# A change to a kernel

A Trainium2 kernel in Tile. Each change is traced through the code before it is run; then its result is given, and at the end why.

## The inputs

From the reference program:

~~~python
D_MODEL = 1024
BATCH = 1
SEQ = 512
DEPTH = 1
ROPE_THETA = 500000.0
NORM_EPS = 1e-6
MLA_HEADS = 8
MLA_NOPE = 64
MLA_ROPE = 32
MLA_V = 64
KV_LORA = 4 * MLA_V
Q_LORA = 3 * KV_LORA
ATTN_Q_BLOCK = 128
MOBA_HEADS = 8
MOBA_HD = 64
MOBA_ROT = MOBA_HD // 4
MOBA_BLOCK = 256
MOBA_TOPK = 3
MOBA_Q_CHUNK = 32
N_GROUPS = 4
EXPERTS_PER_GROUP = 8
N_EXPERTS = N_GROUPS * EXPERTS_PER_GROUP
EXPERT_TOPK = 2
EXPERT_FF = 256
EXPERT_BLOCK = 256
IN_SPLITS = (Q_LORA, KV_LORA, MLA_ROPE,
             MOBA_HEADS * MOBA_HD, MOBA_HEADS * MOBA_HD, MOBA_HEADS * MOBA_HD,
             D_MODEL, D_MODEL)
IN_WIDTH = sum(IN_SPLITS)
kernel_name = 'hybrid_mla_moba_hmoe_block'
_drawn_inputs = setup_inputs
def setup_inputs(seed: int = 0) -> dict:
    key = jax.random.key(seed)
    ks = jax.random.split(key, 20)
    f32 = jnp.float32
    L = DEPTH
    def dense(k, shape, fan_in):
        return jax.random.normal(k, shape, f32) * fan_in ** -0.5
    def gain(k, shape):
        return 1.0 + 0.02 * jax.random.normal(k, shape, f32)
    return {
        'x': jax.random.normal(ks[0], (BATCH, SEQ, D_MODEL), f32),
        'attn_norm': gain(ks[1], (L, D_MODEL)),
        'w_in': dense(ks[2], (L, D_MODEL, IN_WIDTH), D_MODEL),
        'q_norm': gain(ks[3], (L, Q_LORA)),
        'w_uq': dense(ks[4], (L, Q_LORA, MLA_HEADS * (MLA_NOPE + MLA_ROPE)), Q_LORA),
        'kv_norm': gain(ks[5], (L, KV_LORA)),
        'w_ukv': dense(ks[6], (L, KV_LORA, MLA_HEADS * (MLA_NOPE + MLA_V)), KV_LORA),
        'w_o_mla': dense(ks[7], (L, MLA_HEADS * MLA_V, D_MODEL), MLA_HEADS * MLA_V),
        'w_o_moba': dense(ks[8], (L, MOBA_HEADS * MOBA_HD, D_MODEL), MOBA_HEADS * MOBA_HD),
        'w_out': dense(ks[9], (L, D_MODEL, D_MODEL), D_MODEL),
        'ffn_norm': gain(ks[10], (L, D_MODEL)),
        'w_router_group': dense(ks[11], (L, D_MODEL, N_GROUPS), D_MODEL),
        'b_router_group': 0.01 * jax.random.normal(ks[12], (L, N_GROUPS), f32),
        'w_router_expert': dense(ks[13], (L, N_GROUPS, D_MODEL, EXPERTS_PER_GROUP), D_MODEL),
        'b_router_expert': 0.01 * jax.random.normal(ks[14], (L, N_GROUPS, EXPERTS_PER_GROUP), f32),
        'w_exp_gate': dense(ks[15], (L, N_EXPERTS, D_MODEL, EXPERT_FF), D_MODEL),
        'w_exp_up': dense(ks[16], (L, N_EXPERTS, D_MODEL, EXPERT_FF), D_MODEL),
        'w_exp_down': dense(ks[17], (L, N_EXPERTS, EXPERT_FF, D_MODEL), EXPERT_FF),
        'final_norm': gain(ks[18], (D_MODEL,)),
    }
def setup_inputs(seed=0):
    import zlib
    import numpy as np
    out = dict(_drawn_inputs(seed))
    spreads = {}
    factors = {'attn_norm': 4.088,
     'q_norm': 5.575,
     'kv_norm': 8.0,
     'b_router_group': 27.408,
     'b_router_expert': 29.28,
     'final_norm': 8.433,
     'ffn_norm': 8.0}
    for name, (base, spread) in spreads.items():
        noise = np.random.default_rng([zlib.crc32(name.encode()), seed]).standard_normal(out[name].shape)
        drawn = base * np.exp(spread * noise) if base else spread * noise
        out[name] = jnp.asarray(drawn.astype(out[name].dtype))
    for name, factor in factors.items():
        out[name] = (out[name] * factor).astype(out[name].dtype)
    return out
~~~

## The kernel

This version passes the check below. Parts that the changes do not touch are left out, as marked.

~~~python
import math
from contextlib import ExitStack
import numpy as np
import concourse.bass as bass
import concourse.tile as tile
from concourse import mybir
from concourse.masks import make_identity
F32 = mybir.dt.float32
F32R = mybir.dt.float32r
BF16 = mybir.dt.bfloat16
F16 = mybir.dt.float16
I32 = mybir.dt.int32
U32 = mybir.dt.uint32
AF = mybir.ActivationFunctionType
ALU = mybir.AluOpType
AX = mybir.AxisListType
PSUM = bass.MemoryType.PSUM
P = 128
T = 512
NT = T // P
D = 1024
KD = D // P
QL, KVL, KR = 768, 256, 32
CC = QL + KVL + KR
H = 8
EPS = 1e-6
NEG = -1e30
NE = 32
NH = 20
class Layer:
    def __init__(self, ctx, tc, io):
        self.ctx, self.tc, self.nc, self.io = ctx, tc, tc.nc, io
    def evac_split(self, hi, lo, ps):
        nc = self.nc
        nc.scalar.copy(hi, ps)
        return nc.vector.tensor_tensor(lo, ps, hi.bitcast(F32), ALU.subtract)
    def rstd(self, ss, n):
        nc = self.nc
        r = self.small.tile([P, 1], F32, name="rstd", tag="rstd", bufs=4)
        nc.gpsimd.tensor_scalar(r, ss, 1.0 / n, EPS, ALU.mult, ALU.add)
        nc.gpsimd.tensor_tensor(r, r, self.mhalf, ALU.pow)
        return r
    def load_raw(self, src, shape):
        raw = self.wp.tile([P, *shape], F32, name="wraw", tag="wraw")
        self.last_raw = self.nc.sync.dma_start(raw, src)
        return raw
    def split(self, raw, gain=None):
        nc = self.nc
        hi = self.wp.tile(list(raw.shape), F32R, name="whi", tag="whi")
        lo = self.wp.tile(list(raw.shape), F32R, name="wlo", tag="wlo")
        if gain is None:
            nc.scalar.copy(hi, raw)
            nc.vector.tensor_tensor(lo, raw, hi.bitcast(F32), ALU.subtract)
        else:
            for k in range(raw.shape[1]):
                g = gain[:, k:k + 1]
                nc.scalar.mul(hi[:, k], raw[:, k], g)
                nc.vector.scalar_tensor_tensor(lo[:, k], raw[:, k], g, hi[:, k].bitcast(F32), ALU.mult, ALU.subtract)
        return hi, lo
    def load_split(self, src, shape, gain=None):
        return self.split(self.load_raw(src, shape), gain)
    def half(self, name, dt=F32, shape=(2048,)):
        return self.big.tile([P] + list(shape), dt, name=name, tag="big")
    def ktiles(self, name, dt=F32, n=2):
        hs = [self.half(name, dt, (4, T)) for _ in range(n)]
        return hs
    def proj(self, w, groups, act_hi, act_lo, ncols, evac, gain):
        nc = self.nc
        ps = [self.acc.tile([P, 512], F32, name="pacc", tag="acc") for _ in range(NT)]
        ktot = sum(groups)
        k0 = 0
        for nk in groups:
            if self.first_w:
                hi, lo = self.first_w.pop(0)
            else:
                hi, lo = self.load_split(w(k0, nk), (nk, ncols), gain[:, k0:k0 + nk])
            for t in range(NT):
# ... lines 78 to 86 left out
    def rope(self, dst, src, cc, ss, nh, half, f):
        nc = self.nc
        r = 2 * half
        t1 = self.rw.tile([P, nh, r], F32, name="rope1", tag="rope1", bufs=1)
        t2 = self.rw.tile([P, nh, r], F32, name="rope2", tag="rope2", bufs=1)
        def mul(o, a, b):
            nc.vector.scalar_tensor_tensor(o, a, f, b.unsqueeze(1).to_broadcast([P, nh, b.shape[1]]),
                                           ALU.mult, ALU.mult)
        mul(t1, src, cc)
        mul(t2[:, :, 0:half], src[:, :, half:r], ss[:, 0:half])
        mul(t2[:, :, half:r], src[:, :, 0:half], ss[:, half:r])
        nc.vector.tensor_tensor(dst, t1, t2, ALU.add)
    def setup(self):
        nc, tc, ctx, io = self.nc, self.tc, self.ctx, self.io
        self.const = ctx.enter_context(tc.tile_pool(name="const", bufs=1, side="left"))
        self.small = ctx.enter_context(tc.tile_pool(name="small", bufs=1, side="left"))
        self.big = ctx.enter_context(tc.tile_pool(name="big", bufs=16, side="left"))
        c = self.const
        self.ident = c.tile([P, P], F32, name="ident")
        make_identity(nc, self.ident)
        self.mhalf = c.tile([P, 1], F32, name="mhalf")
        nc.gpsimd.memset(self.mhalf, -0.5)
    def load_consts(self):
        nc, io, c = self.nc, self.io, self.rw
        self.mask = c.tile([P, T], BF16, name="mask", bufs=1)
        self.after(nc.gpsimd.dma_start(self.mask, io["mask"]), self.started)
        self.rt = c.tile([P, NT, 96], F32, name="ropet", bufs=1)
        self.load_late(self.rt, io["rope"].rearrange("(t p) c -> p t c", p=P))
        self.ccA = [self.rt[:, t, 0:32] for t in range(NT)]
        self.ssA = [self.rt[:, t, 32:64] for t in range(NT)]
        self.ccB = [self.rt[:, t, 64:80] for t in range(NT)]
        self.ssB = [self.rt[:, t, 80:96] for t in range(NT)]
    def normed_T(self):
# ... lines 120 to 127 left out
        warm = self.mp.tile([P, 512], F32, name="ptr", tag="m")
        for i in range(12):
            nc.tensor.transpose(warm[:, 0:P], self.ident, self.ident)
        E = mybir.EngineType
# ... lines 132 to 156 left out
    def norm_factor(self, r, x, junk, n):
        nc = self.nc
        nc.scalar.activation(junk, x, AF.Square, accum_out=r)
        self.norm_power(r, n)
    def norm_power(self, r, n):
        nc = self.nc
        nc.gpsimd.tensor_scalar(r, r, 1.0 / n, EPS, ALU.mult, ALU.add)
        nc.gpsimd.tensor_tensor(r, r, self.mhalf, ALU.pow)
    def transpose_split(self, src, nblk, dst, k0, t):
        nc = self.nc
        g = 0
        while g < nblk:
            n = min(4 - (k0 + g) % 4, nblk - g)
            ps = self.mp.tile([P, 512], F32, name="ptr", tag="m")
# ... lines 171 to 177 left out
    def w_in_view(self, c0, nc_):
        w = self.io["w_in"][0]
        def v(k0, nk):
            return w[k0 * P:(k0 + nk) * P, c0:c0 + nc_].rearrange("(j p) f -> p j f", p=P)
        return v
    def mla_compress(self):
# ... lines 184 to 186 left out
        W = CC // 3
        for ch in range(3):
            c0 = ch * W
            def evac(t, ps, c0=c0):
                n = min(W, D - c0)
                r = self.r[:, 0, t:t + 1]
                nc.scalar.mul(craw[t // 2][:, t % 2, c0:c0 + n], ps[:, :n], r)
                if n < W:
                    self.rope(self.kr[:, t].unsqueeze(1), ps[:, n:W].unsqueeze(1), self.ccA[t], self.ssA[t], 1, 16, r)
            self.proj(self.w_in_view(c0, W), (4, 4) if ch else (2, 2, 4), *self.hT, W, evac, self.gx)
        self.cT = (self.ktiles("cThi", F32R), self.ktiles("cTlo", F32R))
        junk = self.half("junk2", F32, (2, D))
# ... lines 199 to 205 left out
        ps = self.mp.tile([P, 512], F32, name="ptr", tag="m")
# ... lines 207 to 210 left out
    def mla_qkv(self):
# ... lines 212 to 216 left out
        for ch in range(2):
            def evac(t, ps, ch=ch):
                pv = ps.rearrange("p (h c) -> p h c", c=128)
                kc = self.rw.tile([P, 4, 96], F32, name="kc", tag="rw")
                r = self.r[:, 2, t:t + 1]
                nc.vector.tensor_scalar(self.V[0][:, t, ch * 256:(ch + 1) * 256].rearrange("p (h c) -> p h c", c=64),
                                        pv[:, :, 64:128], r, None, ALU.mult)
                nc.scalar.mul(kc[:, :, 0:64], pv[:, :, 0:64], r)
                nc.gpsimd.tensor_copy(kc[:, :, 64:96], self.kr[:, t].unsqueeze(1).to_broadcast([P, 4, 32]))
                self.head_T(kc, self.kT[ch], t)
# ... lines 227 to 229 left out
        for ch in range(2):
            def evac(t, ps, ch=ch):
                pv = ps[:, :384].rearrange("p (h c) -> p h c", c=96)
                qr = self.rw.tile([P, 4, 96], F32, name="qr", tag="rw")
                r = self.r[:, 1, t:t + 1]
                nc.scalar.mul(qr[:, :, 0:64], pv[:, :, 0:64], r)
                self.rope(qr[:, :, 64:96], pv[:, :, 64:96], self.ccA[t], self.ssA[t], 4, 16, r)
                self.head_T(qr, self.qT[ch], t)
            self.proj(lambda k0, nk, ch=ch: wq[k0 * P:(k0 + nk) * P, ch * 384:(ch + 1) * 384]
                      .rearrange("(j p) f -> p j f", p=P), (3, 3), *self.cT, 384, evac, self.gc)
    def head_T(self, src, dst, t):
        nc = self.nc
        ps = self.mp.tile([P, 512], F32, name="ptr", tag="m")
        for h in range(4):
            nc.tensor.transpose(ps[0:96, h * P:(h + 1) * P], src[:, h], self.ident)
        nc.vector.tensor_copy(dst[0:96, :, t * P:(t + 1) * P],
                              ps[0:96].rearrange("p (a b) -> p a b", b=P))
    def moba_qkv(self):
# ... lines 248 to 250 left out
        for which in range(2):
            def evac(t, ps, which=which):
                pv = ps.rearrange("p (h c) -> p h c", c=64)
                qr = self.rw.tile([P, 8, 64], F32, name="qrb", tag="rw")
                r = self.r[:, 0, t:t + 1]
                nc.scalar.mul(qr[:, :, 16:64], pv[:, :, 16:64], r)
                self.rope(qr[:, :, 0:16], pv[:, :, 0:16], self.ccB[t], self.ssB[t], 8, 8, r)
                qf = qr.rearrange("p h c -> p (h c)")
                pt = self.mp.tile([P, 512], F32, name="ptr", tag="m")
                for m in range(4):
                    nc.tensor.transpose(pt[:, m * P:(m + 1) * P], qf[:, m * P:(m + 1) * P], self.ident)
                nc.vector.tensor_copy(self.QB[which][:, :, t * P:(t + 1) * P],
                                      pt.rearrange("p (a b) -> p a b", b=P))
            self.proj(self.w_in_view(CC + which * 512, 512), (4, 4), *self.hT, 512, evac, self.gx)
        def evac_v(t, ps):
            nc.scalar.mul(self.V[1][:, t, :], ps, self.r[:, 0, t:t + 1])
        self.proj(self.w_in_view(CC + 1024, 512), (4, 4), *self.hT, 512, evac_v, self.gx)
    def attention(self, br, pairs):
        nc = self.nc
        self.oT[br] = (self.half("oThi", F32R, (4, T)), self.half("oTlo", F32R, (4, T)))
        scale = (96 if br == 0 else 64) ** -0.5
        both = [self.acc.tile([P, 512], F32, name="pacc", tag="acc") for _ in range(2)] if br == 1 else None
        seen = None
        for m in pairs:
            O = self.op.tile([P, T], F32, name="O", tag="o")
            for i in range(NT):
                n = (i + 1) * P
                qs = slice(i * P, n)
                S = both or [self.mp.tile([P, 512], F32, name="S", tag="m") for _ in range(2)]
                for h in range(2):
                    if br == 0:
                        hh = 2 * m + h
                        q = self.qT[hh // 4][0:96, hh % 4, qs]
                        k = self.kT[hh // 4][0:96, hh % 4, 0:n]
                    else:
                        q = self.QB[0][64 * h:64 * h + 64, m, qs]
                        k = self.QB[1][64 * h:64 * h + 64, m, 0:n]
                    mm = nc.tensor.matmul(S[h][:, :n], q, k, start=True, stop=True)
                    if both and seen and h == 0:
                        self.after(mm, seen)
                PT = []
                for h in range(2):
                    E = self.rw.tile([P, T], F32, name="E", tag="E", bufs=4)
                    mx = self.small.tile([P, 1], F32, name="mx", tag="mx", bufs=8)
                    sm = self.small.tile([P, 1], F32, name="sm", tag="sm", bufs=8)
# ... lines 296 to 301 left out
                    pt = self.mp.tile([P, 512], F32, name="ptr", tag="m")
                    for k in range(i + 1):
                        nc.tensor.transpose(pt[:, k * P:(k + 1) * P], E[:, k * P:(k + 1) * P], self.ident)
                    ptb = self.rw.tile([P, T], F32, name="PT", tag="PT", bufs=3)
                    if h == 0:
                        nc.scalar.copy(ptb[:, :n], pt[:, :n])
                    else:
                        nc.vector.tensor_copy(ptb[:, :n], pt[:, :n])
                    PT.append(ptb)
                for k in range(i + 1):
                    for h in range(2):
                        hh = 2 * m + h
                        nc.tensor.matmul(O[64 * h:64 * h + 64, qs], self.V[br][:, k, hh * 64:(hh + 1) * 64],
                                         PT[h][:, k * P:(k + 1) * P], start=k == 0, stop=k == i)
            self.evac_split(self.oT[br][0][:, m], self.oT[br][1][:, m], O)
    def gate_T(self, c0):
        nc = self.nc
        G = self.ktiles("gate")
        for ch in range(4):
            hi, lo = self.load_split(self.w_in_view(c0 + ch * 256, 256)(0, KD), (KD, 256), self.gx)
            for dd in range(2):
                d = ch * 2 + dd
                ds = slice(dd * P, (dd + 1) * P)
                ps = self.acc.tile([P, 512], F32, name="pacc", tag="acc")
                for k in range(KD):
                    nc.tensor.matmul(ps, hi[:, k, ds], self.hT[0][k // 4][:, k % 4], start=k == 0, stop=False)
                    nc.tensor.matmul(ps, hi[:, k, ds], self.hT[1][k // 4][:, k % 4], start=False, stop=False)
                    nc.tensor.matmul(ps, lo[:, k, ds], self.hT[0][k // 4][:, k % 4], start=False, stop=k == KD - 1)
                nc.vector.tensor_tensor(G[d // 4][:, d % 4], ps, self.Rb, ALU.mult)
        return G
    def mix(self, Ga, Gb):
        nc, io = self.nc, self.io
        HT = T // 2
        self.mT = [[self.half(n, F32R, (KD, HT)) for _ in range(2)] for n in ("mThi", "mTlo")]
        for ch in range(4):
            cs = slice(ch * 256, (ch + 1) * 256)
            Wa = self.load_split(io["w_o_mla"][0][:, cs].rearrange("(j p) f -> p j f", p=P), (4, 256))
            Wb = self.load_split(io["w_o_moba"][0][:, cs].rearrange("(j p) f -> p j f", p=P), (4, 256))
            for dd in range(2):
                d = ch * 2 + dd
                ds = slice(dd * P, (dd + 1) * P)
                gs = []
                for G, W, br in ((Ga, Wa, 0), (Gb, Wb, 1)):
                    g = G[d // 4][:, d % 4]
                    gs.append(g)
                    nc.scalar.activation(g, g, AF.Sigmoid)
                    ps = self.acc.tile([P, 512], F32, name="pacc", tag="acc")
                    for k in range(4):
                        nc.tensor.matmul(ps, W[0][:, k, ds], self.oT[br][0][:, k], start=k == 0, stop=False)
                        nc.tensor.matmul(ps, W[0][:, k, ds], self.oT[br][1][:, k], start=False, stop=False)
                        nc.tensor.matmul(ps, W[1][:, k, ds], self.oT[br][0][:, k], start=False, stop=k == 3)
                    nc.vector.tensor_tensor(g, g, ps, ALU.mult)
                nc.vector.tensor_tensor(gs[0], gs[0], gs[1], ALU.add)
                for h in range(2):
                    m, hi, lo = gs[0][:, h * HT:(h + 1) * HT], self.mT[0][h][:, d], self.mT[1][h][:, d]
                    nc.scalar.copy(hi, m)
                    nc.vector.tensor_tensor(lo, m, hi.bitcast(F32), ALU.subtract)
    def attn_out(self):
        nc, io = self.nc, self.io
        x2 = [self.half("x2", F32, (2, D)) for _ in range(2)]
        self.x2 = [x2[t // 2][:, t % 2] for t in range(NT)]
        for t in range(NT):
            nc.sync.dma_start(self.x2[t], io["x"][0, t * P:(t + 1) * P, :])
        w = io["w_out"][0].rearrange("(j p) f -> p j f", p=P)
        def mm(ps, t, k, hi, lo):
            ah, al = (self.mT[i][t // 2][:, k, (t % 2) * P:(t % 2 + 1) * P] for i in range(2))
            nc.tensor.matmul(ps, ah, hi, start=k == 0, stop=False)
            nc.tensor.matmul(ps, ah, lo, start=False, stop=False)
            nc.tensor.matmul(ps, al, hi, start=False, stop=k == KD - 1)
        def add(t, ps, cs):
            nc.vector.tensor_tensor(self.x2[t][:, cs], self.x2[t][:, cs], ps, ALU.add)
        ps = [self.acc.tile([P, 512], F32, name="pacc", tag="acc") for _ in range(NT)]
        for g in range(2):
            hi, lo = self.load_split(w[:, 4 * g:4 * g + 4, 0:512], (4, 512))
            for t in range(NT):
                for k in range(4):
                    mm(ps[t], t, 4 * g + k, hi[:, k], lo[:, k])
                if g == 1:
                    add(t, ps[t], slice(0, 512))
        self.x2T = self.bl.tile([P, D], F32, name="x2T", tag="t4", bufs=1).rearrange("p (h c) -> p h c", h=2)
        ws = [self.load_split(w[:, :, c:c + 256], (KD, 256)) for c in (512, 768)]
        self.junk = self.bl.tile([P, D], F32, name="junk", tag="xg", bufs=1)
        self.hot = self.bl.tile([P, T], F32, name="hot", tag="S", bufs=1).rearrange("p (t s) -> p t s", s=P)
        units = [(p, t) for p in range(2) for t in range(NT)]
        lg = self.op.tile([P, T], F32, name="O", tag="o")
        self.lg = lg[:, 0:160].rearrange("p (t c) -> p t c", c=40)
        self.ix = lg[:, 160:176]
        E = mybir.EngineType
        with self.tc.manual_schedule(engines={E.PE, E.DVE, E.Activation, E.Pool}):
            R, last = {}, []
            for u in range(len(units) + 2):
                here = u < len(units)
                cur = R.get(u - 1)
                old = R.pop(u - 2, None)
                if here:
                    p, t = units[u]
                    hi, lo = ws[p]
                    ps = self.acc.tile([P, 512], F32, name="pacc", tag="acc")[:, 0:256]
                    for k in range(0, 3):
                        mm(ps, t, k, hi[:, k], lo[:, k])
                if u == len(units):
                    self.rows_T = [self.acc.tile([P, 512], F32, name="pacc", tag="acc") for _ in range(2)]
                    self.take_rows(0, range(4))
                if u == 2:
                    nc.scalar.activation(self.small.tile([P, 1], F32, name="exp"), self.x2[0][:, 0:1], AF.Exp, scale=0.0)
                if cur:
                    cur.squares()
                    cur.transposes()
                if old and old.p:
                    old.exps()
                if here:
                    for k in range(3, 6):
                        mm(ps, t, k, hi[:, k], lo[:, k])
                if u == len(units):
                    self.take_rows(0, range(4, 6))
                if old and old.p:
                    old.ranks()
                if u == len(units):
                    self.take_rows(0, range(6, 8))
                if cur:
                    cur.products()
                if cur and cur.p:
                    cur.choose_group()
                if u == len(units):
                    self.take_rows(1, range(8))
                    self.take_rows(2, range(8))
                if u == len(units) + 1:
                    for t in range(NT - 1):
                        last[t].slots()
                    self.take_rows(3, range(8))
                if here:
                    for k in range(6, KD):
                        mm(ps, t, k, hi[:, k], lo[:, k])
                    add(t, ps, slice(512 + 256 * p, 768 + 256 * p))
                    R[u] = Route(self, p, t)
                if cur and cur.p:
                    cur.choose_experts()
                    last.append(cur)
                if u == len(units):
                    self.rows = self.clean_rows()
                if u == len(units) + 1:
                    self.first_rows()
                if old and old.p:
                    old.places()
                    old.weights()
            self.last_slots = last[-1].slots
            nc.scalar.dma_start(self.Wd.rearrange("(t p) c -> p t c", p=P), self.W)
    def first_rows(self):
        nc = self.nc
        self.xT0 = self.new_xT()
        for g in range(2):
            self.scale_T(self.rows_T[g], self.xT0, g, 2)
        nc.scalar.activation(self.small.tile([P, 1], F32, name="silu"), self.mhalf, AF.Silu)
        self.xf = self.const.tile([P, NE // 2], F32, name="xf")
        self.xi = self.const.tile([P, NE // 2], I32, name="xi")
    def tokens(self):
        nc = self.nc
        self.last_slots()
        nc.vector.tensor_copy(self.xf, self.ix)
        nc.vector.tensor_scalar(self.xi, self.xf, 1024.0, None, ALU.add)
    def take_rows(self, t, blocks):
        for j in blocks:
            self.nc.tensor.matmul(self.rows_T[j // 4][:, j % 4 * P:(j % 4 + 1) * P],
                                  self.x2[t].rearrange("s (p j) -> s j p", j=KD)[:, j], self.hot[:, t],
                                  start=j % 4 == 0 and t == 0, stop=t == NT - 1, skip_group_check=True)
    def take_weights(self):
        nc = self.nc
        ps = self.mp.tile([P, 512], F32, name="ptr", tag="m")[:, 0:NE + 1]
        for t in range(NT):
            nc.tensor.matmul(ps, self.hot[:, t], self.W[:, t], start=t == 0, stop=t == NT - 1)
        return self.slot_weights(0, ps, nc.vector)
    def clean_rows(self):
        rows = self.new_rows()
        for r in rows:
            self.nc.gpsimd.memset(r, 0.0)
        return rows
    def new_rows(self):
        return (self.bl.tile([P, D], F32, name="xg", tag="xg", bufs=1),
                self.bl.tile([P, NE + 1], F32, name="wg", tag="wg", bufs=2))
    def load_late(self, dst, src):
        self.after(self.nc.sync.dma_start(dst, src), self.first_raw)
    def route_setup(self):
        nc, tc, io, c = self.nc, self.tc, self.io, self.const
        self.dram = dp = self.ctx.enter_context(tc.tile_pool(name="dram", bufs=1, space=bass.MemoryType.DRAM))
        self.x2d = dp.tile([T, D], F32, name="x2d")
        self.Wd = dp.tile([T, NE + 1], F32, name="Wd")
        self.wr = c.tile([P, KD, 40], F32, name="wr")
        nc.gpsimd.memset(self.wr, 0.0)
        self.load_late(self.wr[:, :, 0:4], io["w_router_group"][0].rearrange("(j p) g -> p j g", p=P))
        for g in range(4):
            self.load_late(self.wr[:, :, 8 + 8 * g:16 + 8 * g],
                              io["w_router_expert"][0, g].rearrange("(j p) e -> p j e", p=P))
        self.gpj = c.tile([P, KD], F32, name="gpj")
        self.load_late(self.gpj, io["ffn_norm"][0].rearrange("(p j) -> p j", p=P))
        gcol = c.tile([P, KD], F32, name="gcol")
        self.load_late(gcol, io["ffn_norm"][0].rearrange("(j p) -> p j", p=P))
        nc.vector.tensor_scalar(self.gpj, self.gpj, 32.0, None, ALU.mult)
        nc.vector.tensor_scalar(gcol, gcol, 32.0, None, ALU.mult)
        nc.vector.tensor_tensor(self.wr, self.wr, gcol.unsqueeze(2).to_broadcast([P, KD, 40]), ALU.mult)
        self.rb = c.tile([P, 40], F32, name="rb")
        nc.gpsimd.memset(self.rb, -3e38)
        self.load_late(self.rb[:, 0:4], io["b_router_group"][0:1, :].to_broadcast([P, 4]))
        self.load_late(self.rb[:, 8:40], io["b_router_expert"].rearrange("o g e -> o (g e)")
                          .to_broadcast([P, 32]))
        self.rc = c.tile([P, 33 + NT], F32, name="rc")
        self.load_late(self.rc, io["rconst"])
        self.iota32 = self.rc[:, 0:32]
        self.slot = self.rc[:, 32:33]
        self.token = self.rc[:, 33:33 + NT]
        self.tri = c.tile([P, 2, P], F16, name="tri")
        self.after(nc.gpsimd.dma_start(self.tri, io["tri"]), self.started)
        self.tm = c.tile([P, T], F16, name="tm")
        self.after(nc.gpsimd.dma_start(self.tm, io["tm"]), self.started)
        self.M = c.tile([P, NT, NE], F16, name="M")
        self.sq = c.tile([P, 2, NT], F32, name="sq")
        self.W = c.tile([P, NT, NE + 1], F32, name="W")
        self.iotaU = c.tile([P, NE], U32, name="iotaU")
        nc.vector.tensor_copy(self.iotaU, self.iota32)
    def new_w(self):
        i = self.nw % NH
        self.nw += 1
        if i == 0:
            return self.bl.tile([P, 2048], F32, name="w", tag="w", bufs=1)
        pool, tag = {11: (self.wp, "wraw"), 12: (self.wp, "wraw"), 13: (self.wp, "whi"), 14: (self.wp, "wlo"),
                     19: (self.wp, "wlo")}.get(i, (self.big, "big"))
        return pool.tile([P, 2048], F32, name="w", tag=tag)
    def load(self, dst, src):
        d = self.nc.sync.dma_start(dst, src)
        if len(self.loads) >= 2:
            self.after(d, self.loads[-2])
        self.loads.append(d)
    def load_w(self, src, how):
        w = self.new_w()
        self.load(w, src.rearrange(how, p=P))
        return w
    def after(self, inst, earlier):
        self.tc.add_manual_dep(_ins(inst), _ins(earlier).name,
                               mybir.DependencyInfo(mybir.DependencyClass.Sync, mybir.DependencyReason.DATA),
                               reason="loads in flight")
    def load_gu(self, q):
        io = self.io
        ws = [[self.load_w(io[n][0, 2 * q + e], "(p j) f -> p (j f)") for e in range(2)]
              for n in ("w_exp_gate", "w_exp_up")]
        return list(zip(*ws))
    def load_d(self, q):
        if q == NE // 2 - 1:
            ws = [self.new_w() for _ in range(2)]
            for h in range(2):
                hs = slice(h * 512, h * 512 + 512)
                for e in range(2):
                    src = self.io["w_exp_down"][0, 2 * q + e].rearrange("(p j) d -> p j d", p=P)
                    self.load(ws[e].rearrange("p (j d) -> p j d", j=2)[:, :, hs], src[:, :, hs])
            return ws
        return [self.load_w(self.io["w_exp_down"][0, 2 * q + e], "(p j) d -> p (j d)") for e in range(2)]
    def row_index(self):
        return self.small.tile([P, 1], I32, name="xi", tag="xi", bufs=4)
    def gather_rows(self, xi, rows=None):
        nc = self.nc
        xg, wg = rows or self.new_rows()
        for dst, src in ((xg, self.x2d), (wg, self.Wd)):
            nc.gpsimd.indirect_dma_start(out=dst, out_offset=None, in_=src,
                                         in_offset=bass.IndirectOffsetOnAxis(ap=xi, axis=0),
                                         bounds_check=T - 1, oob_is_err=False)
        return xg, wg
    def slot_weights(self, q, wg, eng):
        sw = self.small.tile([P, 2], F32, name="sw", tag="sw", bufs=3)
        for e in range(2):
            es = slice(64 * e, 64 * e + 64)
            eng.tensor_copy(sw[es, 0:1], wg[es, 2 * q + e:2 * q + e + 1])
        eng.tensor_copy(sw[:, 1:2], wg[:, NE:NE + 1])
        return sw[:, 0:1], sw[:, 1:2]
    def gathered_T(self, xg, xT, g):
        nc = self.nc
        ps = self.mp.tile([P, 512], F32, name="ptr", tag="m")
        for j in range(4):
            nc.tensor.transpose(ps[:, j * P:(j + 1) * P], xg.rearrange("s (p j) -> s j p", j=KD)[:, g * 4 + j], self.ident)
        self.scale_T(ps, xT, g, 2 * (1 - g))
    def scale_T(self, ps, xT, g, n):
        nc = self.nc
        gains = self.gpj[:, g * 4:g * 4 + 4]
        for j in range(n):
            nc.scalar.mul(xT[:, g * 4 + j], ps[:, j * P:(j + 1) * P], gains[:, j:j + 1])
        nc.vector.tensor_tensor(xT[:, g * 4 + n:g * 4 + 4], ps[:, n * P:].rearrange("p (a b) -> p a b", b=P),
                                gains[:, n:4].unsqueeze(2).to_broadcast([P, 4 - n, P]), ALU.mult)
    def new_xT(self):
        return self.bl.tile([P, D], F32, name="xT", tag="t4", bufs=1).rearrange("p (a b) -> p a b", b=P)
    def gate_up(self, gu, xT, r, between):
        nc = self.nc
        GU = [self.gp.tile([P, T], F32, name=n, tag=n) for n in ("G", "U")]
        a = self.bl.tile([P, 256], F32, name="a", tag="a", bufs=1)
# ... lines 592 to 604 left out
    def act_T(self, a, ps):
        nc = self.nc
        for j in range(2):
            nc.tensor.transpose(ps[:, j * P:(j + 1) * P], a[:, j * P:(j + 1) * P], self.ident)
        aT = a.rearrange("p (a b) -> p a b", b=P)
        nc.scalar.copy(aT, ps.rearrange("p (a b) -> p a b", b=P))
        return aT
    def down(self, wd, aT, sw, half):
        return self.down_split(self.down_products(wd, aT, half), sw, half)
    def down_products(self, wd, aT, half):
        nc = self.nc
        yp = self.yp.tile([P, 512], F32, name="yp", tag="y")
        for j in range(2):
            for e in range(2):
                es = slice(64 * e, 64 * e + 64)
                nc.tensor.matmul(yp[es], aT[:, j, es], wd[e][:, j * D + half * 512:j * D + half * 512 + 512],
                                 start=j == 0, stop=j == 1)
        return yp
    def down_split(self, yp, sw, half):
        nc = self.nc
        yh, yl = (self.yhl[:, (2 * half + i) * 512:(2 * half + i + 1) * 512] for i in range(2))
        nc.scalar.mul(yh, yp, sw)
        nc.vector.scalar_tensor_tensor(yl, yp, sw, yh.bitcast(F32), ALU.mult, ALU.subtract)
        return yh, yl
    def one_hot(self, xf):
        S = self.bl.tile([P, T], F32R, name="S", tag="S", bufs=1)
        self.nc.vector.tensor_scalar(S, self.tm, xf, None, ALU.is_equal)
        return S
    def combine(self, S, y, half, t):
        nc = self.nc
        hs = slice(half * 512, half * 512 + 512)
        cp = self.cp.tile([P, 512], F32, name="cp", tag="c")
        nc.tensor.matmul(cp, S[:, t * P:(t + 1) * P], y[0], start=True, stop=False)
        nc.tensor.matmul(cp, S[:, t * P:(t + 1) * P], y[1], start=False, stop=True)
        nc.vector.tensor_tensor(self.x2[t][:, hs], self.x2[t][:, hs], cp, ALU.add)
    def experts(self):
        nc, tc = self.nc, self.tc
        NP = NE // 2
# ... lines 643 to 645 left out
        self.yhl = self.wp.tile([P, 2048], F32R, name="yhl", tag="whi")
        with tc.manual_schedule(engines={mybir.EngineType.PE, mybir.EngineType.Pool}):
            xT, sw, xg = {0: self.xT0}, {}, {}
            S, y, todo = None, None, []
            for q in range(NP):
                if q > 0 and q + 2 < NP:
                    wgu[q + 2], wd[q + 2] = self.load_gu(q + 2), self.load_d(q + 2)
                    if q + 2 == NP - 1:
# ... lines 654 to 656 left out
                def some(n):
                    for _ in range(min(n, len(todo))):
                        self.combine(S, y[todo[0][0]], *todo[0])
                        todo.pop(0)
                def between(j):
                    if q == 0 and j == 2:
                        self.tokens()
                        xg[1] = self.gather_rows(self.xi[:, 1:2], self.rows)
                    if q == 0 and j == 4:
                        sw[0] = self.take_weights()
                    if q == 0 and j == 9:
                        self.count_blocks()
                    if j % 2 and 3 <= j <= 13:
                        some(1)
                a = self.gate_up(wgu.pop(q), xT.pop(q), lambda: sw[q][1], between)
# ... lines 672 to 680 left out
                S = self.one_hot(self.xf[:, q:q + 1])
# ... lines 682 to 684 left out
                if q == NP - 1:
                    self.last(S, dn, aT, sw[q][0])
                    break
                for h in range(2):
                    y[h] = self.down(dn, aT, sw[q][0], h)
    def last(self, S, dn, aT, sw):
        E = mybir.EngineType
        self.out = [self.big.tile([P, 2, D], F32, name="fin", tag="big") for _ in range(2)]
# ... lines 693 to 706 left out
    def load_final(self):
        nc = self.nc
        self.fin = self.big.tile([P, 2, D], F32, name="fin", tag="big")
        nc.sync.dma_start(self.fin[:, 0], self.io["final_norm"].unsqueeze(0).to_broadcast([P, D]))
    def final_squares(self, t):
        ss = self.small.tile([P, 1], F32, name="ss", tag="ss", bufs=4)
        self.nc.scalar.activation(self.fin[:, 1], self.x2[t], AF.Square, accum_out=ss)
        self.rf[t] = self.rstd(ss, D)
    def final_scale(self, t):
        o = self.out[t // 2][:, t % 2]
        self.nc.vector.scalar_tensor_tensor(o, self.x2[t], self.rf[t], self.fin[:, 0], ALU.mult, ALU.mult)
        self.nc.sync.dma_start(self.io["out"][0, t * P:(t + 1) * P, :], o)
    def count_blocks(self):
        nc, c = self.nc, self.const
        ps = self.mp.tile([P, 512], F32, name="ptr", tag="m")
        for u in range(NT):
            nc.tensor.matmul(ps[0:1, 0:NE], self.tri[:, 1, 0:1], self.M[:, u], start=u == 0, stop=u == NT - 1)
        most, nb, ge = (c.tile([1, n], F32, name=m) for m, n in (("most", 1), ("nb", 1), ("ge", NE)))
        nc.vector.tensor_reduce(most, ps[0:1, 0:NE], AX.X, ALU.max)
        nc.vector.scalar_tensor_tensor(ge, self.iota32[0:1], 64.0, most.to_broadcast([1, NE]), ALU.mult, ALU.is_lt,
                                       accum_out=nb)
        self.nblk = c.tile([1, 1], I32, name="nblk")
        nc.vector.tensor_copy(self.nblk, nb)
    def overflow(self):
        nc, tc, io, c = self.nc, self.tc, self.io, self.const
        n = nc.values_load(self.nblk, min_val=0, max_val=T // 64, skip_runtime_bounds_check_because="at most 512 tokens")
        with tc.If(n > 1):
            ov = [self.half("ov", F32, (2048,)) for _ in range(6)]
            zb = self.half("zb", F16, (T,))
            st = self.half("st", F32, (2,))
            slot, ecol = st[:, 0:1], st[:, 1:2]
            zd = self.dram.tile([NE, T], F16, name="Zd")
            zs = self.half("zs", F16, (T,))[0:NE]
            zp = self.mp.tile([P, 512], F32, name="ptr", tag="m")[0:NE]
            for t in range(NT):
                for u in range(t + 1):
                    nc.tensor.matmul(zp[:, t * P:(t + 1) * P], self.M[:, u], self.tri[:, int(u < t)],
                                     start=u == 0, stop=u == t)
            nc.scalar.copy(zs, zp)
            nc.sync.dma_start(zd, zs)
            nc.gpsimd.tensor_copy(slot, self.slot)
            with tc.For_i(1, n):
                nc.gpsimd.tensor_scalar(slot, slot, 64.0, None, ALU.add)
                for e in range(2):
                    nc.gpsimd.memset(ecol[64 * e:64 * e + 64], float(e))
                with tc.For_i(0, NE, 2) as e0:
                    self.overflow_pair(e0, ov, zb, slot, ecol, zd)
            for t in range(NT):
                self.final_squares(t)
                self.final_scale(t)
    def overflow_pair(self, e0, ov, zb, slot, ecol, zd):
        nc, io = self.nc, self.io
        rows = self.new_rows()
        for r in rows:
            nc.gpsimd.memset(r, 0.0)
        for e in range(2):
            es = slice(64 * e, 64 * e + 64)
            for i, n in enumerate(("w_exp_gate", "w_exp_up", "w_exp_down")):
                nc.sync.dma_start(ov[3 * e + i], io[n][0, bass.ds(e0 + e, 1)].rearrange("o (p j) f -> p (o j f)", p=P))
            nc.sync.dma_start(zb[es], zd[bass.ds(e0 + e, 1)].to_broadcast([64, T]))
        xf = self.small.tile([P, 1], F32, name="xf", tag="xf", bufs=6)
        hit = self.mp.tile([P, 512], F32, name="ptr", tag="m")
        nc.vector.scalar_tensor_tensor(hit, zb, slot, self.tm, ALU.is_equal, ALU.mult, accum_out=xf)
        xi = self.row_index()
        nc.gpsimd.tensor_scalar(xi, xf, 1024.0, None, ALU.add)
        xg, wg = self.gather_rows(xi, rows)
        sw = self.small.tile([P, 1], F32, name="sw", tag="sw", bufs=3)
        nc.vector.scalar_tensor_tensor(hit[:, 0:NE], self.iota32, ecol, wg[:, 0:NE], ALU.is_equal, ALU.mult, accum_out=sw)
        nc.gpsimd.tensor_scalar(ecol, ecol, 2.0, None, ALU.add)
        xT = self.new_xT()
        for g in range(2):
            self.gathered_T(xg, xT, g)
        aT = self.act_T(*self.gate_up([(ov[3 * e], ov[3 * e + 1]) for e in range(2)], xT, lambda: wg[:, NE:NE + 1], lambda j: None))
        S = self.one_hot(xf)
        for h in range(2):
            y = self.down([ov[2], ov[5]], aT, sw, h)
            for t in range(NT):
                self.combine(S, y, h, t)
    def run(self):
        tc, ctx = self.tc, self.ctx
        self.oT = [None, None]
        self.nw, self.loads, self.rf = 0, [], {}
        PS = dict(space=PSUM, reuse_waits="tile")
        SB = dict(reuse_waits="tile")
        self.wp = ctx.enter_context(tc.tile_pool(name="wp", bufs=2, side="right", **SB))
        with ExitStack() as a:
            self.acc = a.enter_context(tc.tile_pool(name="acc", bufs=4, **PS))
            self.mp = a.enter_context(tc.tile_pool(name="mp", bufs=3, **PS))
            self.op = a.enter_context(tc.tile_pool(name="op", bufs=1, **PS))
            with tc.tile_pool(name="rw", bufs=2, side="left", **SB) as self.rw:
                self.normed_T()
                self.load_consts()
                self.mla_compress()
                self.route_setup()
                self.mla_qkv()
                self.attention(0, range(4))
                self.moba_qkv()
                self.attention(1, range(4))
            self.bl = ctx.enter_context(tc.tile_pool(name="bl", bufs=3, side="left", **SB))
            Ga = self.gate_T(CC + 1536)
            Gb = self.gate_T(CC + 2560)
            self.mix(Ga, Gb)
            self.attn_out()
        self.gp = ctx.enter_context(tc.tile_pool(name="gp", bufs=1, **PS))
        self.yp = ctx.enter_context(tc.tile_pool(name="yp", bufs=2, **PS))
        self.cp = ctx.enter_context(tc.tile_pool(name="cp", bufs=2, **PS))
        self.mp = ctx.enter_context(tc.tile_pool(name="mp2", bufs=2, **PS))
        self.experts()
        self.overflow()
def _ins(x):
    return getattr(x, "ins", x)
class Route:
    def __init__(self, L, p, t):
        self.L, self.nc, self.p, self.t = L, L.nc, p, t
        self.x2 = L.x2[t]
        self.cols = ((0, 768), (768, D))[p]
        self.ts = slice(t * P, (t + 1) * P)
    def tmp(self, name, shape, dt=F32):
        return self.L.small.tile([P] + shape, dt, name=name, tag=name, bufs=4 if name == "AB" else 2)
    def squares(self):
        nc, L = self.nc, self.L
        c0, c1 = self.cols
        ss = L.sq[:, self.p, self.t:self.t + 1]
        nc.scalar.activation(L.junk[:, c0:c1], self.x2[:, c0:c1], AF.Square, accum_out=ss)
        nc.scalar.dma_start(L.x2d[self.ts, c0:c1], self.x2[:, c0:c1])
        if self.p == 0:
            nc.gpsimd.tensor_scalar(ss, ss, EPS * D, None, ALU.add)
    def transposes(self):
        nc, L = self.nc, self.L
        self.xT = []
        c0, c1 = self.cols
        for a in range(c0, c1, 512):
            n = min(512, c1 - a)
            ps = L.mp.tile([P, 512], F32, name="ptr", tag="m")
            for j in range(n // P):
                nc.tensor.transpose(ps[:, j * P:(j + 1) * P], self.x2[:, a + j * P:a + (j + 1) * P], L.ident)
            xT = L.x2T[:, (a // 512 + self.p) % 2, 0:n]
            nc.scalar.copy(xT, ps[:, 0:n])
            self.xT += [(a // P + j, xT[:, j * P:(j + 1) * P]) for j in range(n // P)]
    def products(self):
        L = self.L
        self.lg = L.lg[:, self.t]
        for j, xT in self.xT:
            self.nc.tensor.matmul(self.lg, xT, L.wr[:, j], start=j == 0 and self.t == 0, stop=j == KD - 1,
                                  skip_group_check=True)
    def choose_group(self):
        nc, L, t = self.nc, self.L, self.t
        self.W = L.W[:, t]
        self.r = self.W[:, NE:NE + 1]
        nc.gpsimd.tensor_tensor(self.r, L.sq[:, 1, t:t + 1], L.sq[:, 0, t:t + 1], ALU.add)
        nc.gpsimd.tensor_tensor(self.r, self.r, L.mhalf, ALU.pow)
        self.lv = self.tmp("lv", [40])
        nc.vector.scalar_tensor_tensor(self.lv, self.lg, self.r, L.rb, ALU.mult, ALU.add)
        self.g8, gi = self.tmp("g8", [8]), self.tmp("gi", [8], U32)
        nc.vector.max(self.g8, self.lv[:, 0:8])
        nc.vector.max_index(gi, self.g8, self.lv[:, 0:8])
        mk = self.tmp("mk", [4])
        nc.vector.tensor_tensor(mk, L.iotaU[:, 0:4], gi[:, 0:1].to_broadcast([P, 4]), ALU.not_equal)
        self.es = self.tmp("es", [32])
        nc.vector.scalar_tensor_tensor(self.es.rearrange("p (g e) -> p g e", g=4),
                                       mk.unsqueeze(2).to_broadcast([P, 4, 8]), NEG,
                                       self.lv[:, 8:40].rearrange("p (g e) -> p g e", g=4), ALU.mult, ALU.add)
    def choose_experts(self):
        nc, L = self.nc, self.L
        self.v8, vi = self.tmp("v8", [8]), self.tmp("vi", [8], U32)
        nc.vector.max(self.v8, self.es)
        nc.vector.max_index(vi, self.v8, self.es)
        self.Mk = self.tmp("Mk", [2, NE])
        nc.vector.tensor_tensor(self.Mk, L.iotaU.unsqueeze(1).to_broadcast([P, 2, NE]),
                                vi[:, 0:2].unsqueeze(2).to_broadcast([P, 2, NE]), ALU.is_equal)
        nc.vector.tensor_tensor(L.M[:, self.t], self.Mk[:, 0], self.Mk[:, 1], ALU.add)
        self.f = self.tmp("f", [8])
        nc.gpsimd.tensor_scalar(self.f[:, 0:1], self.g8[:, 0:1], -1.0, None, ALU.mult)
        nc.gpsimd.tensor_scalar(self.f[:, 1:2], self.v8[:, 0:1], -1.0, None, ALU.mult)
    def ranks(self):
        nc, L, t = self.nc, self.L, self.t
        N = L.mp.tile([P, 512], F32, name="ptr", tag="m")[:, 0:NE]
        for u in range(t + 1):
            nc.tensor.matmul(N, L.tri[:, int(u < t)], L.M[:, u], start=u == 0, stop=u == t)
        self.at(L.hot[:, t].rearrange("p (e s) -> p e s", e=2), N[:, 0:2])
        self.N = N
    def at(self, out, n):
        slots = self.L.tm[:, 0:64].unsqueeze(1).to_broadcast([P, 2, 64])
        self.nc.vector.scalar_tensor_tensor(out, slots, 2049.0, n.unsqueeze(2).to_broadcast([P, 2, 64]),
                                            ALU.add, ALU.is_equal)
    def places(self):
        nc, L, t, N = self.nc, self.L, self.t, self.N
        n = self.tmp("n", [2])
        for c in range(2):
            nc.vector.scalar_tensor_tensor(self.es, self.Mk[:, c], 1.0, N, ALU.mult, ALU.mult, accum_out=n[:, c:c + 1])
        self.at(self.AB[:, :, 0:64], n)
    def slots(self):
        nc, L, t = self.nc, self.L, self.t
        for e in range(2):
            for c in range(2):
                nc.tensor.matmul(L.ix[64 * e:64 * e + 64], self.AB[:, c, 0:64],
                                 self.AB[:, c, 64:96].rearrange("p (q e) -> p e q", e=2)[:, e],
                                 start=False, stop=t == NT - 1 and c == 1, skip_group_check=True)
    def exps(self):
        nc, f = self.nc, self.f
        self.AB = self.tmp("AB", [2, 96], F16)
        nc.scalar.mul(self.AB[:, :, 64:96], self.Mk, self.L.token[:, self.t:self.t + 1])
        nc.scalar.activation(f[:, 3:4], self.v8[:, 1:2], AF.Exp, bias=f[:, 1:2], scale=1.0)
        nc.scalar.activation(self.tmp("eg", [4]), self.lv[:, 0:4], AF.Exp, bias=f[:, 0:1], scale=1.0,
                             accum_out=f[:, 2:3])
    def weights(self):
        nc, f = self.nc, self.f
        sg, e2, den = (f[:, i:i + 1] for i in range(2, 5))
        w = f[:, 6:8]
        nc.vector.scalar_tensor_tensor(den, e2, 1.0, sg, ALU.add, ALU.mult)
        nc.vector.reciprocal(w[:, 0:1], den)
        nc.vector.tensor_tensor(w[:, 1:2], w[:, 0:1], e2, ALU.mult)
        W = self.W[:, 0:NE]
        nc.vector.tensor_scalar(W, self.Mk[:, 0], w[:, 0:1], None, ALU.mult)
        nc.vector.scalar_tensor_tensor(W, self.Mk[:, 1], w[:, 1:2], W, ALU.mult, ALU.add)
def shape_consts():
    out = {}
    def tab(half):
        e = (-np.arange(half, dtype=np.float32) / np.float32(half)).astype(np.float32)
        inv = np.power(np.float32(500000.0), e).astype(np.float32)
        ang = np.arange(T, dtype=np.float32)[:, None] * inv[None, :]
        c, s = np.cos(ang).astype(np.float32), np.sin(ang).astype(np.float32)
        return [c, c, -s, s]
    out["rope"] = np.ascontiguousarray(np.concatenate(tab(16) + tab(8), axis=1))
    q = np.arange(P)[:, None]
    c = np.arange(T)[None, :]
    out["mask"] = np.where(c <= q + 384, np.float32(0), np.float32(NEG)).astype(np.float32)
    tri = np.ones((P, 2, P), np.float32)
    tri[:, 0] = np.arange(P)[:, None] <= np.arange(P)[None, :]
    tri[:, 0] += 1024.0 * np.eye(P)
    out["tri"] = tri
    rc = np.zeros((P, 33 + NT), np.float32)
    rc[:, 0:32] = np.arange(32)
    rc[:, 32] = 1025 + np.arange(P) % 64
# ... lines 941 to 944 left out
INS = ("x", "attn_norm", "w_in", "q_norm", "w_uq", "kv_norm", "w_ukv", "w_o_mla", "w_o_moba", "w_out",
       "ffn_norm", "w_router_group", "b_router_group", "w_router_expert", "b_router_expert",
       "w_exp_gate", "w_exp_up", "w_exp_down", "final_norm")
def body(tc, io):
    with ExitStack() as ctx:
        L = Layer(ctx, tc, io)
        L.setup()
        L.run()
def kernel(**inputs):
# ... lines 954 to 959 left out
    for n, a in data.items():
        arrays[f"in_{n}_dram"] = a = np.ascontiguousarray(a)
        io[n] = nc.dram_tensor(f"in_{n}_dram", a.shape, mybir.dt.from_np(a.dtype), kind="ExternalInput").ap()
    io["out"] = nc.dram_tensor("out_0_dram", (1, T, D), F32, kind="ExternalOutput").ap()
# ... lines 964 to 968 left out
~~~

## The check

Each version is built for the chip and then run in the instruction-level simulator with its race detector on. The run must end, and the outputs must be finite and agree with the reference within bounds. A version can fail by a data race, a semaphore race, a deadlock, NaN or inf, wrong values, a read of memory that it has not written, or a refusal by the build. The simulator fills memory that was never written with NaN and refuses most reads of bytes that still belong to an earlier tile. Tile gives a tile its slot at its first write; tiles of one tag take their slots in the order in which the code first writes them, while other ready work may be reordered; a deadlock over slots is found when the kernel is built. The race detector takes semaphore waits and drains, with what follows from them, as order. Queue order serves between TensorE's matmuls and transposes, except in the row-tile case below; on another engine it does not order a compute instruction's write after an earlier compute instruction's read, whatever the distance. It also counts as data races, when nothing orders them, two engines on one PSUM bank and 32-partition quadrant, reads included; two matmuls from different row tiles of one tiling mode into one bank and quadrant; and two Pool instructions in which different Q7 cores both read or both write the same 16 partitions, the cores being counted from each operand's start partition. A wait on an engine's compute instruction covers its earlier compute instructions. Most reads of SBUF or PSUM bytes last written under another tensor's name are refused, padding included.

## Change 1, to the kernel above

~~~diff
--- before.py
+++ after.py
@@ -420,7 +420,7 @@
                     self.take_rows(0, range(6, 8))
                 if cur:
                     cur.products()
-                if cur and cur.p:
+                if cur and cur.p and t < NT - 1:
                     cur.choose_group()
                 if u == len(units):
                     self.take_rows(1, range(8))
@@ -435,15 +435,19 @@
                     add(t, ps, slice(512 + 256 * p, 768 + 256 * p))
                     R[u] = Route(self, p, t)
                 if cur and cur.p:
+                    if t == NT - 1:
+                        cur.choose_group()
                     cur.choose_experts()
                     last.append(cur)
                 if u == len(units):
+                    last[1].weights()
                     self.rows = self.clean_rows()
                 if u == len(units) + 1:
                     self.first_rows()
                 if old and old.p:
                     old.places()
-                    old.weights()
+                    if old.t != 1:
+                        old.weights()
             self.last_slots = last[-1].slots
             nc.scalar.dma_start(self.Wd.rearrange("(t p) c -> p t c", p=P), self.W)
     def first_rows(self):
@@ -822,7 +826,7 @@
         self.cols = ((0, 768), (768, D))[p]
         self.ts = slice(t * P, (t + 1) * P)
     def tmp(self, name, shape, dt=F32):
-        return self.L.small.tile([P] + shape, dt, name=name, tag=name, bufs=4 if name == "AB" else 2)
+        return self.L.small.tile([P] + shape, dt, name=name, tag=name, bufs=4 if name == "AB" else 3)
     def squares(self):
         nc, L = self.nc, self.L
         c0, c1 = self.cols
~~~

### Trace

1. The diff, hunk by hunk.
 - The early `choose_group()` now also needs `t < NT - 1`. It touches `L.lg` (PSUM tag "o"), `L.W`, and the small tags lv, g8, gi, mk, es.
 - `choose_group()` is added just before `choose_experts()` when `t == NT - 1`, after the unit's products and `add`.
 - `last[1].weights()` is added at `u == len(units)`, on tags f and Mk and on `L.W[:, 1]`.
 - `old.weights()` is skipped when `old.t == 1`.
 - `tmp` gives every tag except AB three buffers instead of two.

2. Which `t` do the conditions see? It is the loop's `t`, not `cur.t`. `units` has 8 entries, with p=1 at u=4..7.
 - u=4: cur is (0,3), so neither branch runs.
 - u=5: t=1, cur.t=0, early call. u=6: t=2, cur.t=1, early call.
 - u=7: t=3, cur.t=2, late call.
 - u=8: `here` is false, so t stays 3 from u=7; cur.t=3, late call.
 - u=9: `for t in range(NT - 1)` leaves t=2, but R has no entry 8, so cur is None.
 Each p=1 Route gets exactly one `choose_group`, before `choose_experts` reads `self.es` and `self.g8`.

3. Does anything between the two positions need its results? At u=7, the lines skipped over are the mm calls and `add(t, ps, ...)`, on acc tiles. At u=8 they are `take_rows(1)` and `take_rows(2)`. The latter read `hot[:, 1]` and `hot[:, 2]`; the second is written by `old.ranks()` earlier in u=8. `exps` for t=2 runs at u=8 and for t=3 at u=9, one trip after the writers of f, v8, Mk and lv. This closes.

4. PSUM bank of `lg`. The late read `self.lv ... self.lg` on DVE is followed by PE `products` for t=3 at u=8 and by `slots` at u=9, both into that bank. Tile tracks the bank and adds the waits. Could that wait form a cycle? DVE at u=7 runs `add`, which waits only on PE matmuls of u=7, then `choose_group(t=2)`, whose PE input `products` is earlier still. PE at u=8 then waits on DVE work already queued earlier. At u=9, `slots` for t=0..2 waits for `choose_group(t=3)`, whose inputs are in u=8. No cycle.

5. Calls of `weights`: t=0 at u=6; t=1 was at u=7 and is now skipped there. At u=8, `last` holds t=0,1,2 and, by the append just above, t=3, so `last[1]` is t=1. t=2 follows at u=8 and t=3 at u=9. Each runs once. Its `e2` and `sg` come from ACT `exps` of t=1 at u=7, and its `self.r` column from Pool at u=6. `Wd` is written after the loop, so it sees all four.

6. Slots for the longer life. Tags f and Mk are first written for t=0,1,2,3 at u=5,6,7,8. With three buffers these take slots 0,1,2,0. The fourth write, in `choose_experts` at u=8, precedes `last[1].weights()`. With two buffers it would wait on t=1's later DVE reads, a cycle. With three it needs only t=0's tile, last read by `weights` at u=6. AB keeps four slots for four Routes. `places` at u=7 still reads Mk of t=1, and its `es` output is that Route's own tile. The other tags have shorter lives and more slots. Deadlock closes.

7. Space. One more buffer, padded to 32 bytes: lv 160, g8 32, gi 32, mk 32, es 128, v8 32, vi 32, Mk 256, f 32, n 32, eg 32, together 800 bytes. Printed left and right pools: big 131072, wp 49152, rw 22016, visible const 5056, small before the change 4384, sum 211680. The Trainium skill gives about 208 KiB usable. That leaves about 1,200 before and about 400 after. `Rb`, `kr`, `r`, `gx` and `gc` are allocated in left-out lines of normed_T and mla_compress, possibly in big slots, so the total cannot be formed. This stays a real risk of a refused build, without a line that proves it.

8. Operands and races. No new instruction kind appears. The Pool operations in `choose_group` use SBUF only (`L.sq`, `self.r`, `L.mhalf`) and all start at partition 0, so the Q7 cores keep their own partitions. DVE still reads `lg` as its single PSUM tensor. `W[:, 1]` is disjoint from the other Routes' columns. The added waits are Tile's; the order within DVE changes but the dependencies are tracked. `clean_rows` and its xg slot are untouched by `weights`.

9. Weighing. Values are unchanged, as each step runs once on the same inputs. The riskiest new access is the u=8 read of t=1's f and Mk, closed by `else 3` with the t=3 tile going to t=0's slot. The only open fault is 800 bytes of SBUF growth near the limit, which would be met first as a build refusal. The forecast is a pass.

Verdict before the run: it passes the check (chance of passing: 84 in 100).

### Result

The version passed the check.

## Why change 1 passed

A near version deadlocked:

~~~text
DeadlockException: Deadlock detected!
Tile f_4303 (needed by I-4304, InstTensorScalarPtr from kernel.py::883) is waiting for a slot of tag 'f' (without tag= or offset=, a tile's tag is its name) of pool 'small' (bufs=2); all of that tag's slots are held by f_4159, f_4233.
Tile Mk_4300 (needed by I-4301, InstTensorTensor from kernel.py::879) is waiting for a slot of tag 'Mk' (without tag= or offset=, a tile's tag is its name) of pool 'small' (bufs=2); all of that tag's slots are held by Mk_4156, Mk_4230.
[cut]
~~~

From that version to this one:

~~~diff
--- before.py
+++ after.py
@@ -827,5 +827,5 @@
         self.ts = slice(t * P, (t + 1) * P)
     def tmp(self, name, shape, dt=F32):
-        return self.L.small.tile([P] + shape, dt, name=name, tag=name, bufs=4 if name == "AB" else 2)
+        return self.L.small.tile([P] + shape, dt, name=name, tag=name, bufs=4 if name == "AB" else 3)
     def squares(self):
         nc, L = self.nc, self.L
~~~

The place most likely to break is the longer life of t=1's `f` and `Mk`. `if old.t != 1:` skips its `weights()` at u=7, and `last[1].weights()` runs at u=8, after `choose_experts()` has first written the tiles of t=3.

First writes of `f` and `Mk` come for t=0, 1, 2, 3 at u=5, 6, 7, 8. With three slots, t=3 takes the slot of t=0, whose last readers are in `old.weights()` at u=6. The line `bufs=4 if name == "AB" else 3` keeps this right.

The near version had `else 2`. There t=2 takes t=0's slot and t=3 needs t=1's, still owed to the later `last[1].weights()`. The message fits: `f_4303` and `Mk_4300` wait while `f_4159, f_4233` and `Mk_4156, Mk_4230` hold all the slots. That these are t=3's tiles waiting on t=1's and t=2's is likely; the message names tiles, not token blocks.

The deciding rule is that slots are given at first write, in code order, within a fixed engine order; it comes from the check's statement, `manual_schedule` in the code, and the message. The moved `choose_group()` calls still run once per block, before `choose_experts()` reads `self.es` and `self.g8`.

The trace in hindsight. The forecast was right. Step 6 decided it: it predicted that two buffers would make the fourth write wait on t=1's later reads and that three free it through t=0's slot, which the near version's message bears out. The recount agrees: 800 bytes of growth, 211680 bytes visible before, about 1,200 bytes left before and about 400 after, against about 208 KiB. Step 7 rested on left-out allocations and held the space doubt open; the passing build settles that the version fits. The pass also bears out the bank ordering that step 4 argued, for the simulator only; no chip run is shown.

To carry over. When a change moves a tile's last reader past the first write of a later tile of the same tag under a fixed engine order, count the tiles live at that write against `bufs`, and add up the space that a larger count costs.
